# A change to a kernel

A Trainium2 kernel in raw Bass. Each change is traced through the code before it is run; then its result is given, and at the end why.

## The inputs

From the reference program:

~~~python
D_MODEL = 1024
BATCH = 1
SEQ = 512
DEPTH = 2
DEC_BATCH = 1
DEC_SEQ = 64
PAST_LEN = 128
CHUNK = 64
N_MIXERS = 2
N_POOL_LAYERS = (DEPTH + 1) // N_MIXERS
N_MLSTM_LAYERS = DEPTH // N_MIXERS
POOL_WINDOWS = (2, 4, 8, 16)
POOL_GROUPS = len(POOL_WINDOWS)
POOL_GROUP_WIDTH = D_MODEL // POOL_GROUPS
POOL_HIST = max(POOL_WINDOWS) - 1
MLSTM_HEADS = 4
MLSTM_DQK = D_MODEL // (2 * MLSTM_HEADS)
MLSTM_DV = D_MODEL // MLSTM_HEADS
MLSTM_QK = MLSTM_HEADS * MLSTM_DQK
MLSTM_V = MLSTM_HEADS * MLSTM_DV
MLSTM_IN = 2 * MLSTM_QK + 2 * MLSTM_V + 2 * MLSTM_HEADS
D_FF = 2816
EPS = 1e-6
kernel_name = 'pool_mlstm_macaron_stream_step'
_drawn_inputs = setup_inputs
def setup_inputs(seed: int = 0) -> dict:
    key = jax.random.key(seed)
    ks = jax.random.split(key, 24)
    f32 = jnp.float32
    def nrm(k, shape, scale):
        return jax.random.normal(k, shape, f32) * scale
    b_f = jnp.broadcast_to(jnp.linspace(3.0, 6.0, MLSTM_HEADS, dtype=f32), (N_MLSTM_LAYERS, MLSTM_HEADS))
    return {
        'x_prompt': nrm(ks[0], (BATCH, SEQ, D_MODEL), 1.0),
        'x_sample': nrm(ks[1], (DEC_BATCH, DEC_SEQ, D_MODEL), 1.0),
        'state_pool': nrm(ks[2], (N_POOL_LAYERS, DEC_BATCH, POOL_HIST, D_MODEL), 1.0),
        'state_mlstm_C': nrm(ks[3], (N_MLSTM_LAYERS, DEC_BATCH, MLSTM_HEADS, MLSTM_DV, MLSTM_DQK), 0.1),
        'state_mlstm_n': nrm(ks[4], (N_MLSTM_LAYERS, DEC_BATCH, MLSTM_HEADS, MLSTM_DQK), 0.1),
        'state_mlstm_m': nrm(ks[5], (N_MLSTM_LAYERS, DEC_BATCH, MLSTM_HEADS), 0.5),
        'norm_ffn1': 1.0 + nrm(ks[6], (DEPTH, D_MODEL), 0.05),
        'ffn1_w_in': nrm(ks[7], (DEPTH, D_MODEL, 2 * D_FF), D_MODEL ** -0.5),
        'ffn1_w_out': nrm(ks[8], (DEPTH, D_FF, D_MODEL), D_FF ** -0.5),
        'norm_mix': 1.0 + nrm(ks[9], (DEPTH, D_MODEL), 0.05),
        'pool_w': nrm(ks[10], (N_POOL_LAYERS, POOL_GROUPS, POOL_GROUP_WIDTH, POOL_GROUP_WIDTH), POOL_GROUP_WIDTH ** -0.5),
        'pool_b': nrm(ks[11], (N_POOL_LAYERS, D_MODEL), 0.02),
        'pool_scale': 1.0 + nrm(ks[12], (N_POOL_LAYERS, D_MODEL), 0.1),
        'mlstm_w_in': nrm(ks[13], (N_MLSTM_LAYERS, D_MODEL, MLSTM_IN), D_MODEL ** -0.5),
        'mlstm_b_i': nrm(ks[14], (N_MLSTM_LAYERS, MLSTM_HEADS), 0.1),
        'mlstm_b_f': b_f + nrm(ks[15], (N_MLSTM_LAYERS, MLSTM_HEADS), 0.1),
        'mlstm_norm': 1.0 + nrm(ks[16], (N_MLSTM_LAYERS, MLSTM_V), 0.05),
        'mlstm_w_out': nrm(ks[17], (N_MLSTM_LAYERS, MLSTM_V, D_MODEL), MLSTM_V ** -0.5),
        'norm_ffn2': 1.0 + nrm(ks[18], (DEPTH, D_MODEL), 0.05),
        'ffn2_w_in': nrm(ks[19], (DEPTH, D_MODEL, 2 * D_FF), D_MODEL ** -0.5),
        'ffn2_w_out': nrm(ks[20], (DEPTH, D_FF, D_MODEL), D_FF ** -0.5),
        'norm_final': 1.0 + nrm(ks[21], (D_MODEL,), 0.05),
    }
def setup_inputs(seed=0):
    import zlib
    import numpy as np
    out = dict(_drawn_inputs(seed))
    spreads = {}
    factors = {'state_mlstm_n': 8.0, 'state_mlstm_m': 8.0, 'mlstm_norm': 3.12}
    for name, (base, spread) in spreads.items():
        noise = np.random.default_rng([zlib.crc32(name.encode()), seed]).standard_normal(out[name].shape)
        drawn = base * np.exp(spread * noise) if base else spread * noise
        out[name] = __import__('jax').numpy.asarray(drawn.astype(out[name].dtype))
    for name, factor in factors.items():
        out[name] = (out[name] * factor).astype(out[name].dtype)
    return out
~~~

## The kernel

This version passes the check below. Parts that the changes do not touch are left out, as marked.

~~~python
import concourse.bass as bass
from concourse import mybir
P = 128
D_MODEL = 1024
DT = D_MODEL // P
SEQ, DEC_SEQ = 512, 64
TOK = SEQ + DEC_SEQ
HALF = TOK // 2
D_FF = 2816
# ... lines 10 to 17 stand in the diff
NB = SEQ // CH + 1
EPS = 1e-6
RING, RAW = 4, 2
U_IN, U_OUT = 2 * FT, 3 * DT
FFN_UNITS = U_IN + U_OUT
U_A = 0
U_POOL = U_A + FFN_UNITS
U_B = U_POOL + GROUPS
U_C = U_B + FFN_UNITS
U_M = U_C + FFN_UNITS
N_PROJ = 3 * DT
U_MOUT = U_M + 1 + N_PROJ
U_D = U_MOUT + DT
# ... lines 31 to 39 left out
def encoder_step(nc, a):
# ... lines 41 to 43 left out
    def sb(name, shape, dt=F32, at=None):
        size = 4
        for s in shape[1:]:
            size *= s
        offset = place[0] if at is None else at
        if at is None:
# ... lines 50 to 56 stand in the diff
    w_raw = sb("w_raw", [P, RAW, 8 * P])
    w_hi, w_lo = sb("w_hi", [P, RING, 8 * P], F32R), sb("w_lo", [P, RING, 8 * P], F32R)
    rstd = sb("rstd", [P, TOK])
    rows_at = place[0]
    tmp = sb("tmp", [P, 2, TOK])
    sumsq, sq = sb("sumsq", [P, TOK]), sb("sq", [P, TOK])
    gains = sb("gains", [P, 7, DT])
    vecs = sb("vecs", [P, 3, DT])
    pool_bs = sb("pool_bs", [P, DT])
    mean_w = sb("mean_w", [P, P])
# ... lines 67 to 74 stand in the diff
    mend = sb("mend", [P, 6, HEADS])
    w_write = sb("w_write", [P, NB, HEADS])
    carry = sb("carry", [P, 4, HEADS])
# ... lines 78 to 81 left out
    def over(name, shape):
        size = 4
        for s in shape[1:]:
            size *= s
        offset = cursor[0]
# ... lines 87 to 95 stand in the diff
    k_t = over("k_t", [P, HEADS, TOK])
    v_one = over("v_one", [P, NB, HEADS, DV + 1])
    k_w = over("k_w", [P, NB, HEADS, P])
    og = over("og", [P, DT, TOK])
    m_b = over("m_b", [P, HEADS, TOK])
# ... lines 101 to 108 stand in the diff
    def pair(b):
        return ps[:, b:b + 2, 0:HALF]
    def halves(ap):
        return ap.rearrange("p (h n) -> p h n", h=2)
    def f32(ap):
        return ap.bitcast(F32)
    sem = nc.alloc_semaphore
    raw_landed = [sem(f"raw_landed{s}") for s in range(RAW)]
    hi_split, lo_split, unit_used = sem("hi_split"), sem("lo_split"), sem("unit_used")
    x_landed = [sem(f"x_landed{j}") for j in range(DT)]
    gains_landed, consts_landed = sem("gains_landed"), sem("consts_landed")
    mean_made, consts_made = sem("mean_made"), sem("consts_made")
    x_ready = sem("x_ready")
    u_hi_ready, u_ready = sem("u_hi_ready"), sem("u_ready")
    sq_step, sumsq_ready = sem("sq_step"), sem("sumsq_ready")
    sq_last = sem("sq_last")
    norm_psum, norm_root, rstd_ready = sem("norm_psum"), sem("norm_root"), sem("rstd_ready")
# ... lines 126 to 128 left out
    class Ffn:
        def __init__(self, name, base, norm, u_base, w_in, w_out):
            self.base, self.norm, self.u_base, self.w_in, self.w_out = base, norm, u_base, w_in, w_out
            self.gate_scaled = sem(name + "_gate_scaled")
            self.silu_done = sem(name + "_silu_done")
            self.mul_done = sem(name + "_mul_done")
            self.psum_read = sem(name + "_psum_read")
# ... lines 136 to 149 stand in the diff
    proj_read = sem("proj_read")
    gate_abs, gate_exp, gate_log = sem("gate_abs"), sem("gate_exp"), sem("gate_log")
    rows_ready, enm_row = sem("rows_ready"), sem("enm_row")
    core_psum, dve_took, act_took = sem("core_psum"), sem("dve_took"), sem("act_took")
    ends_ready, factors_ready = sem("ends_ready"), sem("factors_ready")
# ... lines 155 to 159 left out
    var_ready, root_done, scale_ready, h_scaled = (
        sem("var_ready"), sem("root_done"), sem("scale_ready"), sem("h_scaled"))
    og_ready, u_free = sem("og_ready"), sem("u_free")
    y_psum, y_read, y_hi, y_lo = sem("y_psum"), sem("y_read"), sem("y_hi"), sem("y_lo")
    out_tile, out_pool = sem("out_tile"), sem("out_pool")
# ... lines 165 to 170 stand in the diff
               [("vt", 4), ("vt", 5), ("sk", 3)], [("vt", 6), ("sk", 4)], [("vt", 7)]]
    ITEM_AT = [sum(map(len, AFTER_V[:t])) for t in range(10)]
# ... lines 173 to 179 left out
    ROUNDS = [(0, 2, CH), (2, 4, CH), (4, 5, DEC_SEQ)]
# ... lines 181 to 184 left out
    with block as block:
        @block.sync
        def _(sp):
            def load(n, src, i=0, step=0):
                if n >= RAW:
                    sp.wait_ge(lo_split, n - RAW + 1 + step * i)
                sp.dma_start(w_raw[:, n % RAW, 0:src.shape[1]], src).then_inc(raw_landed[n % RAW], 16)
# ... lines 192 to 197 stand in the diff
                        slot = (f.base + s) % RAW
                        sp.dma_start(w_raw[:, slot, :], f.w_in[2 * i + s, :, :]) \
                            .then_inc(raw_landed[slot], 16)
                with sp.Fori(0, DT // 2) as i:
                    for jj in range(2):
                        k = 0
                        for s, size in enumerate(OUT_UNIT):
                            n = f.base + U_IN + 3 * jj + s
                            sp.wait_ge(lo_split, n - RAW + 1 + 6 * i)
                            sp.dma_start(w_raw[:, n % RAW, 0:size * P],
                                         f.w_out[2 * i + jj, :, k * P:(k + size) * P]) \
# ... lines 209 to 214 stand in the diff
            load_ffn(ffn_c)
            load(U_M, a["mlstm_gates"])
# ... lines 217 to 229 left out
            for j in (2, 3, 0, 4, 5, 1, 6, 7):
# ... lines 231 to 234 left out
                sp.dma_start(a["y"][:, j, :], x[:, j, :]).then_inc(stores, 16)
            sp.wait_ge(stores, 16 * DT)
        @block.gpsimd
        def _(pool):
            pool.memset(mean_w[:, :], 1.0 / D_MODEL).then_inc(mean_made, 1)
# ... lines 240 to 259 stand in the diff
                    pool.tensor_tensor(sumsq[:, :], x[:, j, :], x[:, j, :], ALU.mult).then_inc(sq_step, 1)
                    steps[0] += 1
# ... lines 262 to 272 left out
            def squares_after(norm, tiles=DT):
                pool.wait_ge(norm_psum, norm)
                for j in range(tiles):
                    pool.wait_ge(x_ready, DT * norm + j + 1)
                    square(j, tiles - 1)
# ... lines 278 to 319 stand in the diff
                pool.wait_ge(scale_ready, c // 2 + 1)
                pool.tensor_tensor(v_one[0:n, c, :, 0:DV], v_one[0:n, c, :, 0:DV],
# ... lines 322 to 325 left out
            for j in range(N_POOL_OUT):
                pool.wait_ge(rstd_copied, 1)
# ... lines 328 to 337 stand in the diff
                size = unit_blocks(n) * P
                if n >= U_END:
# ... lines 340 to 343 left out
                if n == U_M:
                    src = w_raw[:, n % RAW, 0:64].rearrange("p (k g c) -> p k g c", k=8, g=2)
                    dst = w_hi[:, n % RING, :].rearrange("p (k g c) -> p k g c", k=8, g=4)
                    act.activation(dst[:, :, 0:2, 0:4], src, ACT.Copy).then_inc(hi_split, 1)
                else:
# ... lines 349 to 355 stand in the diff
                act.activation(halves(rstd[:, :]), pair(6), ACT.Sqrt, bias=eps_col[:, :]) \
                    .then_inc(norm_root, 1)
            def last_square(norm):
                act.activation(warm[:, :], eps_col[:, :], ACT.Sqrt)
                act.wait_ge(sumsq_ready, norm + 1)
                act.wait_ge(x_ready, DT * (norm + 1))
                act.activation(sq[:, :], x[:, DT - 1, :], ACT.Square).then_inc(sq_last, 1)
            def root_cols(norm, n):
                act.wait_ge(norm_psum, norm + 1)
                act.activation(rms_col[:, 0:n], ps[:, 5, 0:n], ACT.Sqrt, bias=eps_col[:, :])
                act.activation(rms_col[0:DEC_SEQ, SAMPLE_COL:SAMPLE_COL + 1],
                               ps[0:DEC_SEQ, 5, SAMPLE_COL:SAMPLE_COL + 1], ACT.Sqrt,
                               bias=eps_col[0:DEC_SEQ, :]).then_inc(norm_root, 1)
# ... lines 369 to 400 left out
            act.wait_ge(gains_landed, 16)
            for j in range(DT):
                act.wait_ge(x_landed[j], 16)
# ... lines 404 to 443 stand in the diff
            ffn(ffn_c, 4)
            root(N_MIX)
# ... lines 446 to 492 left out
            for j in range(DT):
# ... lines 494 to 496 left out
                elif middle:
                    c = middle[1]
                    _, L = block_cols(c)
# ... lines 500 to 508 left out
                if j - 1 in BEFORE_ROOT:
# ... lines 510 to 512 left out
                    act.activation(hv[0:L, first:end, :], hv[0:L, first:end, :], ACT.Sqrt,
                                   scale=1.0 / DV, bias=eps_col[0:L, :]).then_inc(root_done, 1)
# ... lines 515 to 517 left out
            act.wait_ge(state_ready, NB)
            act.dma_start(a["c_prompt"], c_st[:, 2, :, :]).then_inc(c_out_done, 16)
# ... lines 520 to 526 stand in the diff
                if j < DT - 1:
                    act.wait_ge(u_free, j + 1)
                act.wait_ge(x_ready, 5 * DT + j + 1)
# ... lines 530 to 540 left out
        def _(dve):
            order = [0]
            def link(ins):
                order[0] += 1
                ins.then_inc(dve_order, 1)
                dve.wait_ge(dve_order, order[0])
            def lo(n, i=0):
# ... lines 548 to 551 left out
                if n == U_M:
                    src = w_raw[:, n % RAW, 0:64].rearrange("p (k g c) -> p k g c", k=8, g=2)
                    parts = [w[:, n % RING, :].rearrange("p (k g c) -> p k g c", k=8, g=4)[:, :, 0:2, 0:4]
                             for w in (w_hi, w_lo)]
                    dve.tensor_tensor(parts[1], src, f32(parts[0]), ALU.subtract).then_inc(lo_split, 1)
                else:
                    dve.tensor_tensor(w_lo[:, n % RING, 0:size], w_raw[:, n % RAW, 0:size],
# ... lines 559 to 566 stand in the diff
                dve.wait_ge(rstd_ready, norm + 1)
# ... lines 568 to 575 stand in the diff
                rstd_of(f.norm)
                def tile(t, i, ahead):
                    used = f.base + 2 * t + RING * i
                    dve.wait_ge(unit_used, used + 1)
# ... lines 580 to 609 left out
            dve.wait_ge(gains_landed, 16)
            for j in range(DT):
                dve.wait_ge(x_landed[j], 16)
# ... lines 613 to 670 stand in the diff
                .then_inc(proj_read, 1)
            last = dve.tensor_tensor(halves(r_a[:, :]), ps[0:4, 4:6, 0:HALF], halves(rstd[0:4, :]), ALU.mult)
            last.then_inc(proj_read, 1)
# ... lines 674 to 700 left out
            def item(kind, n, k):
# ... lines 702 to 706 left out
                elif kind == "mb" and n == HEADS - 1:
# ... lines 708 to 713 left out
                    dve.tensor_tensor(w_write[0:DEC_SEQ, 4, :], cols[0:DEC_SEQ, 36:40], mend[0:DEC_SEQ, 5, :],
                                      ALU.subtract)
                    dve.tensor_tensor(carry[:, 0:3, :], mend[:, 0:3, :], mend[:, 1:4, :], ALU.subtract)
# ... lines 717 to 722 stand in the diff
                        last = dve.scalar_tensor_tensor(probs[0:L, h, c0:c0 + L], m_b[0:L, h, c0:c0 + L],
                                                        cols[0:L, a0 + h:a0 + h + 1], later[0:L, 0:L],
                                                        ALU.subtract, ALU.max)
                    last.then_inc(expo_ready, 1)
# ... lines 727 to 744 left out
            def chunk(kind, c):
                _, L = block_cols(c)
# ... lines 747 to 782 left out
            for j in range(DT):
# ... lines 784 to 792 left out
                    variance(BEFORE_ROOT.index(j))
                if j - 1 in BEFORE_ROOT:
# ... lines 795 to 801 stand in the diff
                b = 4 + 2 * (j % 2)
                dve.wait_ge(y_psum, j + 1)
# ... lines 804 to 808 left out
                dve.scalar_tensor_tensor(tmp[:, j % 2, SEQ:TOK], ps[:, b + 1, 0:DEC_SEQ], vecs[:, 2, j:j + 1],
                                         og[:, j, SEQ:TOK], ALU.mult, ALU.mult).then_inc(y_read, 1)
                if j >= 1:
                    y_low(j - 1)
            y_low(DT - 1)
# ... lines 814 to 827 stand in the diff
            for c in range(NB):
                _, L = block_cols(c)
# ... lines 830 to 837 left out
        def _(pe):
            def block_mm(n, kk, k, bank, first, last):
                w_h, w_l = (w[:, n % RING, kk * P:(kk + 1) * P] for w in (w_hi, w_lo))
                m_h, m_l = k
                for p, (w, m) in enumerate(((w_h, m_h), (w_h, m_l), (w_l, m_h))):
                    for h in range(2):
                        mm = pe.matmul(ps[:, bank + h, 0:HALF], w, m[:, h * HALF:(h + 1) * HALF],
                                       start=first and p == 0, stop=last and p == 2)
                return mm
            def u_tile(k):
                return u_hi[:, k, :], u_lo[:, k, :]
            def project(n, bank, i=0, ready=None, base=0, middle=None, each=None):
                pe.wait_ge(lo_split, n + 1 + RING * i)
                for k in range(DT):
                    if ready is not None:
                        pe.wait_ge(ready, base + k + 1)
                    mm = block_mm(n, k, u_tile(k), bank, k == 0, k == DT - 1)
                    if k == DT - 1:
                        mm.then_inc(unit_used, 1)
                    elif each is not None:
                        mm.then_inc(each, 1)
                    if k == 3 and middle:
                        middle()
            def norm(n):
                pe.wait_ge(sumsq_ready, n + 1)
                for h in range(2):
                    mm = pe.matmul(ps[:, 6 + h, 0:HALF], mean_w[:, :], sumsq[:, h * HALF:(h + 1) * HALF],
                                   start=True, stop=True)
                mm.then_inc(norm_psum, 1)
            def norm_cols(n):
                pe.wait_ge(sumsq_ready, n + 1)
                pe.wait_ge(sq_last, {N_POOL: 1, N_FINAL: 1}[n])
                for c in range(NB):
                    c0, L = block_cols(c)
                    col = c if c < NB - 1 else SAMPLE_COL
                    pe.matmul(ps[0:L, 5, col:col + 1], sumsq[:, c0:c0 + L], mean_w[:, 0:1],
# ... lines 874 to 879 stand in the diff
                    if ahead:
                        ahead(k)
                    pe.wait_ge(ready, base + k + 1)
                    for s in range(2):
                        if k == 0:
                            pe.wait_ge(lo_split, n + s + 1)
                        mm = block_mm(n + s, k, u_tile(k), bank + 2 * s, k == 0, k == DT - 1)
# ... lines 887 to 906 stand in the diff
                        project(f.base + 2 * t, 4 * t, i)
                        project(f.base + 2 * t + 1, 4 * t + 2, i)
                with pe.Fori(0, DT // 4) as i:
                    for jj in range(4):
                        pe.wait_ge(f.psum_read, FT - 1)
                        pe.wait_ge(x_ready, DT * (f.norm + 1) + (4 * i + jj - 1 if jj else 3 * i))
                        k = 0
                        for s, size in enumerate(OUT_UNIT):
                            n = f.base + U_IN + 3 * jj + s
                            pe.wait_ge(lo_split, n + 1 + 3 * 4 * i)
                            for kk in range(size):
                                if jj == 0:
                                    pe.wait_ge(f.h_ready, k + 1)
                                mm = block_mm(n, kk, (h_hi[:, k, :], h_lo[:, k, :]), 2 * (jj % 2),
                                              k == 0, k == FT - 1)
                                k += 1
                            mm.then_inc(unit_used, 1)
            pe.wait_ge(mean_made, 1)
            for _ in range(18):
# ... lines 926 to 946 stand in the diff
                if g > 2:
# ... lines 948 to 1049 left out
            for c in range(NB):
# ... lines 1051 to 1053 left out
                while t < c0 + L:
                    h = t // HALF
                    e = min(c0 + L, (h + 1) * HALF)
                    mm = pe.matmul(ps[:, 6 + h, t - h * HALF:e - h * HALF], mean_w[0:L, :],
                                   diag[0:L, c, t - c0:e - c0], start=True, stop=True)
                    t = e
# ... lines 1060 to 1065 stand in the diff
    import numpy as np
    import concourse.bacc as bacc
# ... lines 1068 to 1076 left out
    gains = np.stack([f1[0], mx[0], f2[0], f1[1], mx[1], f2[1], np.asarray(norm_final)], 1)
    vecs = np.stack([np.asarray(v)[0] for v in (pool_b, pool_scale, mlstm_norm)], 1)
# ... lines 1079 to 1084 stand in the diff
        "gains": _tiles(gains).transpose(0, 2, 1),
        "vecs": _tiles(vecs).transpose(0, 2, 1),
# ... lines 1087 to 1120 left out
~~~

## The check

Each version is built for the chip and then run in the instruction-level simulator with its race detector on. The run must end, and the outputs must be finite and agree with the reference within bounds. A version can fail by a data race, a semaphore race, a deadlock, NaN or inf, wrong values, a read of memory that it has not written, or a refusal by the build. The simulator fills memory that was never written with NaN and refuses most reads of bytes that still belong to an earlier tile. The race detector takes semaphore waits and drains, with what follows from them, as order. Queue order serves between TensorE's matmuls and transposes, except in the row-tile case below; on another engine it does not order a compute instruction's write after an earlier compute instruction's read, whatever the distance. It also counts as data races, when nothing orders them, two engines on one PSUM bank and 32-partition quadrant, reads included; two matmuls from different row tiles of one tiling mode into one bank and quadrant; and two Pool instructions in which different Q7 cores both read or both write the same 16 partitions, the cores being counted from each operand's start partition. A wait on an engine's compute instruction covers its earlier compute instructions. Most reads of SBUF or PSUM bytes last written under another tensor's name are refused, padding included.

## Change 1, to the kernel above

~~~diff
--- before.py
+++ after.py
@@ -10,8 +10,7 @@
 FT = D_FF // P
 HIST = 15
 GROUPS = 4
-EXT = TOK + 2 * HIST
-PROMPT0, SAMPLE0 = HIST, HIST + SEQ + HIST
+IN, NEXT, START, LAST, BAND = 0, 128, 128 + HIST, 128 + 2 * HIST, 128 + 2 * HIST + DEC_SEQ
 HEADS = 4
 DV = 256
 CH = 128
@@ -50,7 +49,7 @@
             place[0] += (size + 31) // 32 * 32
         return nc.alloc_sbuf_tensor_at(name, shape, dt, offset=offset)
     x = sb("x", [P, DT, TOK])
-    u_hi, u_lo = sb("u_hi", [P, DT, TOK], F32R), sb("u_lo", [P, DT, TOK], F32R)
+    u_hi, u_lo = sb("u_hi", [P, DT, TOK + HIST], F32R), sb("u_lo", [P, DT, TOK + HIST], F32R)
     scratch = place[0]
     h_hi, h_lo = sb("h_hi", [P, FT, TOK], F32R), sb("h_lo", [P, FT, TOK], F32R)
     scratch_end = place[0]
@@ -67,8 +66,6 @@
     warm = sb("warm", [P, 1])
     rms_col = sb("rms_col", [P, 40])
     ident = sb("ident", [P, P])
-    later = sb("later", [P, P])
-    corr = sb("corr", [P, GROUPS, 16])
     eps_col, one_col = sb("eps_col", [P, 1]), sb("one_col", [P, 1])
     gate_b, m_first = sb("gate_b", [4, 2]), sb("m_first", [4, 1])
     cols = sb("cols", [P, 44])
@@ -87,9 +84,10 @@
         cursor[0] += (size + 31) // 32 * 32
         assert cursor[0] <= scratch_end, name
         return sb(name, shape, at=offset)
-    ext = over("ext", [P, DT, EXT])
-    win_a, win_p = over("win_a", [P, 2, 2, EXT]), over("win_p", [P, 2, 2, EXT])
+    z = over("z", [P, GROUPS, NB, 2 * P])
     pool_y = over("pool_y", [P, 2, TOK])
+    state = over("state", [P, 2, DT, HIST])
+    bands = sb("bands", [P, GROUPS, BAND], at=rows_at)
     cursor[0] = scratch
     q_t = over("q_t", [P, HEADS, TOK])
     junk = sb("junk", [P, DV], at=cursor[0])
@@ -101,8 +99,11 @@
     probs = over("probs", [P, HEADS, TOK])
     c_st = over("c_st", [P, 3, HEADS, DV + 1])
     sel = over("sel", [4, HEADS, P])
+    later = over("later", [P, P])
     cursor[0] = scratch
     diag = over("diag", [P, NB, P])
+    hist = sb("hist", [P, DT, HIST], at=scratch)
+    assert GROUPS * BAND <= 2 * TOK
     row = [sb(f"row{n}", [4, TOK], at=rows_at + n * TOK * 4) for n in range(4)]
     r_a, r_f, r_e, r_m = row
     ps = nc.alloc_psum_tensor("ps", [P, 8, 512], F32)
@@ -136,14 +137,14 @@
             self.h_hi_ready = sem(name + "_h_hi_ready")
             self.h_ready = sem(name + "_h_ready")
     ffn_a = Ffn("a", U_A, 0, 0, a["ffn1_in"][0], a["ffn1_out"][0])
-    ffn_b = Ffn("b", U_B, 2, 8, a["ffn2_in"][0], a["ffn2_out"][0])
-    ffn_c = Ffn("c", U_C, 3, 16, a["ffn1_in"][1], a["ffn1_out"][1])
-    ffn_d = Ffn("d", U_D, 5, 32, a["ffn2_in"][1], a["ffn2_out"][1])
+    ffn_b = Ffn("b", U_B, 2, 16, a["ffn2_in"][0], a["ffn2_out"][0])
+    ffn_c = Ffn("c", U_C, 3, 24, a["ffn1_in"][1], a["ffn1_out"][1])
+    ffn_d = Ffn("d", U_D, 5, 40, a["ffn2_in"][1], a["ffn2_out"][1])
     N_POOL, N_MIX, N_FINAL = 1, 4, 6
     N_POOL_OUT = 2
-    hist_landed, ext_zero, ext_scaled = sem("hist_landed"), sem("ext_zero"), sem("ext_scaled")
-    pool_win, pool_win_step = sem("pool_win"), sem("pool_win_step")
-    diff_ready, diff_hi, diff_lo = sem("diff_ready"), sem("diff_hi"), sem("diff_lo")
+    hist_hi, hist_lo, bands_landed = sem("hist_hi"), sem("hist_lo"), sem("bands_landed")
+    z_dve, z_act = sem("z_dve"), sem("z_act")
+    state_step, state_made = sem("state_step"), sem("state_made")
     pool_psum, pool_y_ready = sem("pool_psum"), sem("pool_y_ready")
     pool_out_done, m_out_done, c_out_done = sem("pool_out_done"), sem("m_out_done"), sem("c_out_done")
     state_landed, sel_made = sem("state_landed"), sem("sel_made")
@@ -165,6 +166,9 @@
     SAMPLE_COL = 39
     def block_cols(c):
         return c * CH, (CH if c < NB - 1 else DEC_SEQ)
+    def z_place(g, c, rows):
+        at = 2 * P * ((6, 7, 8, 9, 5)[c] if g % 2 else c)
+        return ps[0:rows, at // 512, at % 512:at % 512 + 2 * P]
     FIRST_UNITS = [0, 4, 6]
     AFTER_V = [[("cols", 0), ("mb", 0)], [("mb", 1), ("mb", 2)], [("mb", 3), ("vt", 0)],
                [("vt", 1), ("sk", 0)], [("vt", 2), ("sk", 1)], [("vt", 3), ("sk", 2)],
@@ -192,6 +196,9 @@
             def load_ffn(f, first=0):
                 for n in range(first):
                     load(f.base + n, f.w_in[n, :, :])
+                if first:
+                    for j in range(2, DT):
+                        sp.dma_start(x[:, j, :], a["x"][:, j, :]).then_inc(x_landed[j], 16)
                 with sp.Fori(first // 2, FT) as i:
                     for s in range(2):
                         sp.wait_ge(lo_split, f.base + s - RAW + 1 + 2 * i)
@@ -209,6 +216,8 @@
                                 .then_inc(raw_landed[n % RAW], 16)
                             k += size
             load_ffn(ffn_a, first=2)
+            sp.wait_ge(ffn_a.h_ready, FT)
+            sp.dma_start(bands[:, :, :], a["bands"]).then_inc(bands_landed, 16)
             for g in range(GROUPS):
                 load(U_POOL + g, a["pool_w"][g, :, :])
             load_ffn(ffn_b)
@@ -240,20 +249,14 @@
             pool.dma_start(vecs[:, :, :], a["vecs"]).then_inc(consts_landed, 16)
             pool.dma_start(gate_b[:, :], a["gate_b"]).then_inc(consts_landed, 16)
             pool.dma_start(m_first[:, :], a["state_m"]).then_inc(consts_landed, 16)
+            pool.dma_start(hist[:, :, :], a["pool_hist"]).then_inc(consts_landed, 16)
             pool.memset(eps_col[:, :], EPS)
             pool.memset(one_col[:, :], 1.0)
             pool.memset(ident[:, :], 0.0)
-            pool.memset(later[:, :], 0.0)
-            for g in range(GROUPS):
-                w = 2 << g
-                for t in range(w - 1):
-                    pool.memset(corr[:, g, t:t + 1], w / (t + 1.0))
             pool.memset(dd[:, :, :], 0.0).then_inc(consts_made, 1)
             pool.wait_ge(consts_made, 1)
             pool.affine_select(out=ident[:, :], in_=ident[:, :], compare_op=ALU.not_equal, fill=1.0,
-                               base=0, pattern=[[-1, P]], channel_multiplier=1)
-            pool.affine_select(out=later[:, :], in_=later[:, :], compare_op=ALU.is_ge, fill=1e30,
-                               base=0, pattern=[[1, P]], channel_multiplier=-1).then_inc(consts_made, 1)
+                               base=0, pattern=[[-1, P]], channel_multiplier=1).then_inc(consts_made, 1)
             steps = [0]
             def square(j, last=DT - 1):
                 if j == 0:
@@ -278,42 +281,32 @@
             for j in range(DT):
                 pool.wait_ge(x_landed[j], 16)
                 square(j)
-            squares_after(1)
-            g = GROUPS - 1
-            pool.wait_ge(norm_psum, 2)
-            pool.memset(ext[:, :, 0:HIST], 0.0).then_inc(ext_zero, 1)
-            pool.dma_start(ext[:, :, PROMPT0 + SEQ:SAMPLE0], a["pool_hist"]).then_inc(hist_landed, 16)
-            pool.wait_ge(ext_scaled, 1)
+            squares_after(1, DT - 1)
             pool.wait_ge(rstd_ready, N_POOL + 1)
-            for j in (2 * g, 2 * g + 1):
-                pool.tensor_tensor(ext[:, j, PROMPT0:PROMPT0 + SEQ], ext[:, j, PROMPT0:PROMPT0 + SEQ],
-                                   rstd[:, 0:SEQ], ALU.mult).then_inc(pool_win_step, 1)
-                pool.tensor_tensor(ext[:, j, SAMPLE0:EXT], ext[:, j, SAMPLE0:EXT],
-                                   rstd[:, SEQ:TOK], ALU.mult).then_inc(pool_win_step, 1)
-            pool.wait_ge(ext_zero, 1)
-            pool.wait_ge(hist_landed, 16)
-            pool.wait_ge(pool_win_step, 4)
-            src, width = ext[:, 2 * g:2 * g + 2, :], 1
-            for s in range(g + 1):
-                dst = win_p[:, s % 2, :, :]
-                lo = 2 * width - 1
-                add = pool.tensor_tensor(dst[:, :, lo:EXT], src[:, :, lo:EXT],
-                                         src[:, :, lo - width:EXT - width], ALU.add)
-                if s < g:
-                    add.then_inc(pool_win_step, 1)
-                    pool.wait_ge(pool_win_step, 5 + s)
-                else:
-                    add.then_inc(pool_win, 1)
-                src, width = dst, 2 * width
+            for s, end in enumerate((SEQ, TOK)):
+                pool.tensor_tensor(state[:, s, :, :], x[:, :, end - HIST:end],
+                                   rms_col[:, 4 + HIST * s:4 + HIST * (s + 1)].unsqueeze(1)
+                                   .to_broadcast([P, DT, HIST]), ALU.mult).then_inc(state_step, 1)
+            pool.wait_ge(state_step, 2)
+            for s in range(2):
+                last = pool.tensor_tensor(state[:, s, :, :], state[:, s, :, :],
+                                          gains[:, N_POOL, :].unsqueeze(2).to_broadcast([P, DT, HIST]), ALU.mult)
+            last.then_inc(state_made, 1)
+            pool.wait_ge(state_made, 1)
+            for s, name in enumerate(("pool_prompt", "pool_sample")):
+                pool.dma_start(a[name], state[:, s, :, :]).then_inc(pool_out_done, 16)
             squares_after(2)
             squares_after(3)
             squares_after(4)
             pool.wait_ge(norm_psum, N_MIX + 1)
+            pool.memset(later[:, :], 0.0)
             pool.memset(sel[:, :, :], 0.0).then_inc(sel_made, 1)
             pool.wait_ge(sel_made, 1)
             pool.affine_select(out=sel[:, :, :], in_=sel[:, :, :], compare_op=ALU.not_equal, fill=1.0,
                                base=0, pattern=[[-1, HEADS], [0, P]], channel_multiplier=1) \
                 .then_inc(sel_made, 1)
+            pool.affine_select(out=later[:, :], in_=later[:, :], compare_op=ALU.is_ge, fill=1e30,
+                               base=0, pattern=[[1, P]], channel_multiplier=-1)
             pool.memset(v_one[:, :, :, DV:DV + 1], 1.0).then_inc(sel_made, 1)
             for c in range(NB):
                 _, n = block_cols(c)
@@ -328,10 +321,9 @@
                 pool.tensor_tensor(x[:, j, :], tmp[:, j, :], rstd[:, :], ALU.mult).then_inc(out_pool, 1)
         @block.scalar
         def _(act):
-            for j in range(DT):
-                act.dma_start(x[:, j, :], a["x"][:, j, :]).then_inc(x_landed[j], 16)
-                if j == 0:
-                    act.dma_start(gains[:, :, :], a["gains"]).then_inc(gains_landed, 16)
+            act.dma_start(x[:, 0, :], a["x"][:, 0, :]).then_inc(x_landed[0], 16)
+            act.dma_start(gains[:, :, :], a["gains"]).then_inc(gains_landed, 16)
+            act.dma_start(x[:, 1, :], a["x"][:, 1, :]).then_inc(x_landed[1], 16)
             act.wait_ge(mean_made, 1)
             act.activation(warm[:, :], mean_w[:, 0:1], ACT.Copy)
             def hi(n, i=0):
@@ -349,7 +341,7 @@
                     act.activation(w_hi[:, n % RING, 0:size], w_raw[:, n % RAW, 0:size], ACT.Copy) \
                         .then_inc(hi_split, 1)
             def u_high(j, norm):
-                act.activation(u_hi[:, j, :], x[:, j, :], ACT.Copy, scale=gains[:, norm, j:j + 1]) \
+                act.activation(u_hi[:, j, 0:TOK], x[:, j, :], ACT.Copy, scale=gains[:, norm, j:j + 1]) \
                     .then_inc(u_hi_ready, 1)
             def root(norm):
                 act.wait_ge(norm_psum, norm + 1)
@@ -404,40 +396,43 @@
                 u_high(j, 0)
                 if j in FIRST_UNITS:
                     hi(FIRST_UNITS.index(j) + 1)
+            act.wait_ge(consts_landed, 64)
+            act.activation(u_hi[:, :, TOK:TOK + HIST], hist[:, :, :], ACT.Copy).then_inc(hist_hi, 1)
             act.wait_ge(consts_made, 2)
-            ffn(ffn_a, None)
-            root(N_POOL)
-            act.wait_ge(x_ready, 2 * DT)
-            for j in (DT - 2, DT - 1):
-                act.activation(ext[:, j, PROMPT0:PROMPT0 + SEQ], x[:, j, 0:SEQ], ACT.Copy,
-                               scale=gains[:, N_POOL, j:j + 1])
-                last = act.activation(ext[:, j, SAMPLE0:EXT], x[:, j, SEQ:TOK], ACT.Copy,
-                                      scale=gains[:, N_POOL, j:j + 1])
-            last.then_inc(ext_scaled, 1)
+            ffn(ffn_a, N_POOL)
+            last_square(N_POOL)
+            root_cols(N_POOL, 4 + 2 * HIST)
             def pool_out(g):
                 for m in range(2):
                     j = 2 * g + m
                     if m == 0:
-                        act.wait_ge(pool_psum, g + 1)
+                        act.wait_ge(pool_psum, 2 * g + 1)
                     else:
-                        act.wait_ge(unit_used, U_POOL + g + 1)
+                        act.wait_ge(pool_psum, 2 * g + 2)
                     if j >= 2:
                         act.wait_ge(x_ready, 2 * DT + j - 1)
-                    act.activation(halves(pool_y[:, m, :]), pair(2 * (j % 2)), ACT.Identity,
+                    act.activation(pool_y[:, m, 0:SEQ], ps[:, 6 + m, :], ACT.Identity,
+                                   scale=vecs[:, 1, j:j + 1], bias=pool_bs[:, j:j + 1])
+                    act.activation(pool_y[:, m, SEQ:TOK], ps[:, 5, P * m:P * m + DEC_SEQ], ACT.Identity,
                                    scale=vecs[:, 1, j:j + 1], bias=pool_bs[:, j:j + 1]) \
                         .then_inc(pool_y_ready, 1)
                 for m in range(2):
                     act.wait_ge(x_ready, 2 * DT + 2 * g + m + 1)
                     u_high(2 * g + m, 2)
                 hi(U_B + g)
+            act.wait_ge(rstd_ready, N_POOL + 1)
             for g in range(GROUPS):
-                act.wait_ge(diff_ready, g + 1)
-                act.activation(u_hi[:, 2 * g:2 * g + 2, :], tmp[:, :, :], ACT.Copy).then_inc(diff_hi, 1)
-                if g >= 1:
-                    pool_out(g - 1)
-            act.dma_start(a["pool_prompt"], ext[:, :, PROMPT0 + SEQ - HIST:PROMPT0 + SEQ]) \
-                .then_inc(pool_out_done, 16)
-            act.dma_start(a["pool_sample"], ext[:, :, EXT - HIST:EXT]).then_inc(pool_out_done, 16)
+                act.wait_ge(unit_used, U_POOL + g + 1)
+                for c in (2, 3):
+                    act.activation(z[:, g, c, :], z_place(g, c, P), ACT.Copy, scale=rms_col[:, c:c + 1])
+                act.activation(z[0:DEC_SEQ, g, 4, :], z_place(g, 4, DEC_SEQ), ACT.Copy,
+                               scale=rms_col[0:DEC_SEQ, SAMPLE_COL:SAMPLE_COL + 1])
+                act.activation(z[DEC_SEQ:DEC_SEQ + HIST, g, 4, :],
+                               z_place(g, 4, DEC_SEQ + HIST)[DEC_SEQ:DEC_SEQ + HIST, :], ACT.Copy) \
+                    .then_inc(z_act, 1)
+                if g >= 2:
+                    pool_out(g - 2)
+            pool_out(GROUPS - 2)
             pool_out(GROUPS - 1)
             act.wait_ge(pool_out_done, 32)
             ffn(ffn_b, 3)
@@ -520,7 +515,7 @@
             act.dma_start(a["c_sample"], c_st[:, 0, :, :]).then_inc(c_out_done, 16)
             for j in range(DT):
                 act.wait_ge(y_read, j + 1)
-                act.activation(u_hi[:, j, :], tmp[:, j % 2, :], ACT.Copy).then_inc(y_hi, 1)
+                act.activation(u_hi[:, j, 0:TOK], tmp[:, j % 2, :], ACT.Copy).then_inc(y_hi, 1)
             for j in range(DT - 1):
                 hi(U_MOUT + RING + j)
             for j in range(DT):
@@ -559,8 +554,8 @@
                                       f32(w_hi[:, n % RING, 0:size]), ALU.subtract).then_inc(lo_split, 1)
             def u_low(j, norm, count):
                 dve.wait_ge(u_hi_ready, count)
-                dve.scalar_tensor_tensor(u_lo[:, j, :], x[:, j, :], gains[:, norm, j:j + 1],
-                                         f32(u_hi[:, j, :]), ALU.mult, ALU.subtract).then_inc(u_ready, 1)
+                dve.scalar_tensor_tensor(u_lo[:, j, 0:TOK], x[:, j, :], gains[:, norm, j:j + 1],
+                                         f32(u_hi[:, j, 0:TOK]), ALU.mult, ALU.subtract).then_inc(u_ready, 1)
             def rstd_of(norm):
                 dve.wait_ge(norm_root, norm + 1)
                 dve.reciprocal(rstd[:, :], rstd[:, :]).then_inc(rstd_ready, 1)
@@ -568,8 +563,9 @@
             def rstd_cols(norm, n):
                 dve.wait_ge(norm_root, norm + 1)
                 dve.reciprocal(rms_col[:, 0:n], rms_col[:, 0:n])
-                link(dve.reciprocal(rms_col[0:DEC_SEQ, SAMPLE_COL:SAMPLE_COL + 1],
-                                    rms_col[0:DEC_SEQ, SAMPLE_COL:SAMPLE_COL + 1]))
+                dve.reciprocal(rms_col[0:DEC_SEQ, SAMPLE_COL:SAMPLE_COL + 1],
+                               rms_col[0:DEC_SEQ, SAMPLE_COL:SAMPLE_COL + 1]).then_inc(rstd_ready, 1)
+                dve.wait_ge(rstd_ready, norm + 1)
             def scaled(dst, bank):
                 return dve.tensor_tensor(halves(dst), pair(bank), halves(rstd[:, :]), ALU.mult)
             def ffn(f, next_norm, next_u):
@@ -613,58 +609,36 @@
                 u_low(j, 0, j + 1)
                 if j in FIRST_UNITS:
                     lo(FIRST_UNITS.index(j) + 1)
-            dve.wait_ge(consts_landed, 48)
+            dve.wait_ge(consts_landed, 64)
+            dve.wait_ge(hist_hi, 1)
+            dve.tensor_tensor(u_lo[:, :, TOK:TOK + HIST], hist[:, :, :], f32(u_hi[:, :, TOK:TOK + HIST]),
+                              ALU.subtract).then_inc(hist_lo, 1)
             dve.tensor_tensor(pool_bs[:, :], vecs[:, 0, :], vecs[:, 1, :], ALU.mult) \
                 .then_inc(x_ready, DT)
-            ffn(ffn_a, None, 0)
-            rstd_of(N_POOL)
-            dve.wait_ge(consts_made, 2)
+            ffn(ffn_a, N_POOL, 8)
+            rstd_cols(N_POOL, 4 + 2 * HIST)
             def pool_x(g):
                 for m in range(2):
                     j = 2 * g + m
                     dve.wait_ge(pool_y_ready, j + 1)
+                    if j == 0:
+                        dve.wait_ge(state_made, 1)
                     dve.tensor_tensor(x[:, j, :], x[:, j, :], pool_y[:, m, :], ALU.add).then_inc(x_ready, 1)
                 for m in range(2):
-                    u_low(2 * g + m, 2, DT + 2 * g + m + 1)
+                    u_low(2 * g + m, 2, 2 * DT + 2 * g + m + 1)
                 lo(U_B + g)
             for g in range(GROUPS):
-                w = 2 << g
-                if g < GROUPS - 1:
-                    for j in (2 * g, 2 * g + 1):
-                        dve.scalar_tensor_tensor(ext[:, j, PROMPT0:PROMPT0 + SEQ], x[:, j, 0:SEQ],
-                                                 gains[:, N_POOL, j:j + 1], rstd[:, 0:SEQ], ALU.mult, ALU.mult)
-                        last = dve.scalar_tensor_tensor(ext[:, j, SAMPLE0:EXT], x[:, j, SEQ:TOK],
-                                                        gains[:, N_POOL, j:j + 1], rstd[:, SEQ:TOK],
-                                                        ALU.mult, ALU.mult)
-                    link(last)
-                    if g == 0:
-                        dve.wait_ge(ext_zero, 1)
-                        dve.wait_ge(hist_landed, 16)
-                    src, width = ext[:, 2 * g:2 * g + 2, :], 1
-                    for s in range(g + 1):
-                        dst = win_a[:, s % 2, :, :]
-                        first = 2 * width - 1
-                        link(dve.tensor_tensor(dst[:, :, first:EXT], src[:, :, first:EXT],
-                                               src[:, :, first - width:EXT - width], ALU.add))
-                        src, width = dst, 2 * width
-                else:
-                    dve.wait_ge(pool_win, 1)
-                    src = win_p[:, g % 2, :, :]
-                head = src[:, :, PROMPT0:PROMPT0 + w - 1]
-                link(dve.tensor_tensor(head, head,
-                                       corr[:, g, 0:w - 1].unsqueeze(1).to_broadcast([P, 2, w - 1]), ALU.mult))
-                for t0, e0, n in ((0, PROMPT0, SEQ), (SEQ, SAMPLE0, DEC_SEQ)):
-                    last = dve.scalar_tensor_tensor(tmp[:, :, t0:t0 + n], src[:, :, e0:e0 + n], 1.0 / w,
-                                                    ext[:, 2 * g:2 * g + 2, e0:e0 + n], ALU.mult, ALU.subtract)
-                last.then_inc(diff_ready, 1)
-                dve.wait_ge(diff_hi, g + 1)
-                dve.tensor_tensor(u_lo[:, 2 * g:2 * g + 2, :], tmp[:, :, :], f32(u_hi[:, 2 * g:2 * g + 2, :]),
-                                  ALU.subtract).then_inc(diff_lo, 1)
-                if g >= 1:
-                    pool_x(g - 1)
+                dve.wait_ge(unit_used, U_POOL + g + 1)
+                for c in range(2):
+                    last = dve.tensor_scalar(z[:, g, c, :], z_place(g, c, P), rms_col[:, c:c + 1], None,
+                                             ALU.mult)
+                last.then_inc(z_dve, 1)
+                if g >= 2:
+                    pool_x(g - 2)
+            pool_x(GROUPS - 2)
             pool_x(GROUPS - 1)
-            ffn(ffn_b, 3, 16)
-            ffn(ffn_c, 4, 24)
+            ffn(ffn_b, 3, 24)
+            ffn(ffn_c, 4, 32)
             rstd_of(N_MIX)
             dve.wait_ge(unit_used, U_M + 1)
             dve.tensor_tensor(halves(r_f[:, :]), ps[32:36, 4:6, 0:HALF], halves(rstd[32:36, :]), ALU.mult) \
@@ -717,6 +691,8 @@
                     dve.tensor_tensor(carry[:, 3, :], mend[:, 4, :], mend[:, 5, :], ALU.subtract) \
                         .then_inc(ends_ready, 1)
                 elif kind == "sk":
+                    if n == 0:
+                        dve.wait_ge(sel_made, 3)
                     c0, L = block_cols(n)
                     a0 = 4 * n if n < NB - 1 else 36
                     for h in range(HEADS):
@@ -795,7 +771,7 @@
                     head_scale(BEFORE_ROOT.index(j - 1))
             def y_low(j):
                 dve.wait_ge(y_hi, j + 1)
-                dve.tensor_tensor(u_lo[:, j, :], tmp[:, j % 2, :], f32(u_hi[:, j, :]), ALU.subtract) \
+                dve.tensor_tensor(u_lo[:, j, 0:TOK], tmp[:, j % 2, :], f32(u_hi[:, j, 0:TOK]), ALU.subtract) \
                     .then_inc(y_lo, 1)
             dve.wait_ge(m_out_done, 32)
             for j in range(DT):
@@ -814,14 +790,14 @@
             for j in range(DT):
                 if j == DT - 1:
                     for jj in range(DT - 2):
-                        u_low(jj, 5, 4 * DT + jj + 1)
+                        u_low(jj, 5, 5 * DT + jj + 1)
                 dve.wait_ge(unit_used, U_MOUT + j + 1)
                 dve.tensor_tensor(halves(x[:, j, :]), halves(x[:, j, :]), pair(2 * (j % 2)), ALU.add) \
                     .then_inc(x_ready, 1)
                 if j < DT - 1:
                     lo(U_MOUT + RING + j)
             for j in (DT - 2, DT - 1):
-                u_low(j, 5, 4 * DT + j + 1)
+                u_low(j, 5, 5 * DT + j + 1)
             lo(U_MOUT + RING + DT - 1)
             ffn(ffn_d, None, 0)
             rstd_cols(N_FINAL, 4)
@@ -874,6 +850,11 @@
                               start=True, stop=False)
                     mm = pe.matmul(ps[0:L, 5, col:col + 1], sq[:, c0:c0 + L], mean_w[:, 0:1],
                                    start=False, stop=True)
+                if n == N_POOL:
+                    for s, end in enumerate((SEQ, TOK)):
+                        at = ps[:, 5, 4 + HIST * s:4 + HIST * (s + 1)]
+                        pe.matmul(at, mean_w[:, :], sumsq[:, end - HIST:end], start=True, stop=False)
+                        mm = pe.matmul(at, mean_w[:, :], sq[:, end - HIST:end], start=False, stop=True)
                 mm.then_inc(norm_psum, 1)
             def project_two(n, bank, ready, base, ahead=None):
                 for k in range(DT):
@@ -887,20 +868,23 @@
                         if k == DT - 1:
                             mm.then_inc(unit_used, 1)
             def ffn(f):
-                for t in range(2):
-                    if t == 0 and f.norm == 0:
-                        project_two(f.base, 0, u_ready, 0)
-                        norm(0)
-                        continue
-                    if t == 0:
-                        pe.wait_ge(x_ready, DT * (f.norm + 1) - 1)
-                    project(f.base + 2 * t, 4 * t, ready=u_ready if t == 0 else None, base=f.u_base)
-                    if t == 0:
-                        norm(f.norm)
-                        pe.wait_ge(x_ready, DT * (f.norm + 1))
-                    else:
-                        pe.wait_ge(norm_root, f.norm + 1)
-                    project(f.base + 2 * t + 1, 4 * t + 2)
+                if f is ffn_a:
+                    project_two(f.base, 0, u_ready, f.u_base)
+                    project(f.base + 2, 4)
+                    norm(f.norm)
+                elif f is ffn_b:
+                    project_two(f.base, 0, u_ready, f.u_base)
+                    norm(f.norm)
+                    project(f.base + 2, 4)
+                else:
+                    pe.wait_ge(x_ready, DT * (f.norm + 1) - 1)
+                    project(f.base, 0, ready=u_ready, base=f.u_base)
+                    norm(f.norm)
+                    pe.wait_ge(x_ready, DT * (f.norm + 1))
+                    project(f.base + 1, 2)
+                    project(f.base + 2, 4)
+                pe.wait_ge(norm_root, f.norm + 1)
+                project(f.base + 3, 6)
                 with pe.Fori(1, FT // 2) as i:
                     for t in range(2):
                         pe.wait_ge(f.psum_read, 2 * i + t - 1)
@@ -926,21 +910,57 @@
                 pe.matmul(ps[:, 7, 0:P], mean_w[:, :], mean_w[:, :], start=True, stop=True)
             pe.wait_ge(consts_made, 2)
             ffn(ffn_a)
-            pe.wait_ge(x_ready, 2 * DT)
-            norm(N_POOL)
-            for g in range(GROUPS):
+            def pool_project(g):
                 pe.wait_ge(lo_split, U_POOL + g + 1)
-                pe.wait_ge(diff_lo, g + 1)
+                pe.wait_ge(u_ready, DT + 2 * g + 2)
+                w_h, w_l = (w[:, (U_POOL + g) % RING, :] for w in (w_hi, w_lo))
+                if g >= 2:
+                    pe.wait_ge(z_dve, g - 1)
+                    pe.wait_ge(z_act, g - 1)
+                for c in range(NB):
+                    if g == 0 and c == NB - 1:
+                        pe.wait_ge(x_ready, 2 * DT)
+                    c0, L = block_cols(c)
+                    if c == NB - 1:
+                        L += HIST
+                    for k in range(2):
+                        u_h, u_l = (u[:, 2 * g + k, c0:c0 + L] for u in (u_hi, u_lo))
+                        for p, (u, w) in enumerate(((u_h, w_h), (u_h, w_l), (u_l, w_h))):
+                            mm = pe.matmul(z_place(g, c, L), u, w[:, 2 * P * k:2 * P * (k + 1)],
+                                           start=k == 0 and p == 0, stop=k == 1 and p == 2)
+                mm.then_inc(unit_used, 1)
+            def pool_windows(g):
+                pe.wait_ge(z_dve, g + 1)
+                pe.wait_ge(z_act, g + 1)
                 for m in range(2):
                     j = 2 * g + m
                     if j >= 2:
                         pe.wait_ge(pool_y_ready, j - 1)
-                    for k in range(2):
-                        mm = block_mm(U_POOL + g, 2 * k + m, u_tile(2 * g + k), 2 * (j % 2), k == 0, k == 1)
-                    mm.then_inc((pool_psum, unit_used)[m], 1)
+                    zs = [z[:, g, c, m * P:(m + 1) * P] for c in range(NB - 1)]
+                    pe.matmul(ps[:, 6 + m, 0:HIST], zs[0], bands[:, g, START:LAST], start=True, stop=True)
+                    pe.matmul(ps[:, 6 + m, HIST:CH], zs[0], bands[:, g, IN + HIST:NEXT], start=True, stop=True)
+                    for c in range(1, NB - 1):
+                        pe.matmul(ps[:, 6 + m, c * CH:(c + 1) * CH], zs[c], bands[:, g, IN:NEXT],
+                                  start=True, stop=False)
+                        pe.matmul(ps[:, 6 + m, c * CH:c * CH + HIST], zs[c - 1], bands[:, g, NEXT:START],
+                                  start=False, stop=True)
+                    rows = DEC_SEQ + HIST
+                    pe.matmul(ps[:, 5, P * m:P * m + DEC_SEQ], z[0:rows, g, NB - 1, m * P:(m + 1) * P],
+                              bands[0:rows, g, LAST:BAND], start=True, stop=True).then_inc(pool_psum, 1)
+            pe.wait_ge(x_ready, 2 * DT - 1)
+            pe.wait_ge(hist_lo, 1)
+            pool_project(0)
+            norm_cols(N_POOL)
+            pool_project(1)
+            pool_project(2)
+            pe.wait_ge(bands_landed, 16)
+            pool_windows(0)
+            pool_project(3)
+            for g in range(1, GROUPS):
+                pool_windows(g)
             ffn(ffn_b)
             ffn(ffn_c)
-            project(U_M, 4, ready=u_ready, base=3 * DT)
+            project(U_M, 4, ready=u_ready, base=4 * DT)
             norm(N_MIX)
             pe.wait_ge(x_ready, 5 * DT)
             for g in range(1, 9):
@@ -1060,6 +1080,20 @@
             mm.then_inc(spread, 1)
 def _tiles(v):
     return v.reshape((DT, P) + v.shape[1:]).swapaxes(0, 1)
+def _bands():
+    import numpy as np
+    bands = np.zeros((P, GROUPS, BAND), np.float32)
+    for g in range(GROUPS):
+        w = 2 << g
+        s, t = np.arange(P)[:, None], np.arange(P)[None, :]
+        inside = (s <= t) & (s > t - w)
+        bands[:, g, IN:NEXT] = inside / w - (s == t)
+        bands[:, g, NEXT:START] = (s > P + t[:, :HIST] - w) / w
+        bands[:, g, START:LAST] = (inside / np.minimum(t + 1, w) - (s == t))[:, :HIST]
+        bands[:DEC_SEQ, g, LAST:BAND] = bands[:DEC_SEQ, g, IN:IN + DEC_SEQ]
+        past = np.arange(-HIST, 0)[:, None]
+        bands[DEC_SEQ:DEC_SEQ + HIST, g, LAST:BAND] = (past > t[:, :DEC_SEQ] - w) / w
+    return bands
 def kernel(x_prompt, x_sample, state_pool, state_mlstm_C, state_mlstm_n, state_mlstm_m, norm_ffn1,
            ffn1_w_in, ffn1_w_out, norm_mix, pool_w, pool_b, pool_scale, mlstm_w_in, mlstm_b_i, mlstm_b_f,
            mlstm_norm, mlstm_w_out, norm_ffn2, ffn2_w_in, ffn2_w_out, norm_final):
@@ -1079,6 +1113,7 @@
     ins = {
         "x": _tiles(np.concatenate([np.asarray(x_prompt)[0], np.asarray(x_sample)[0]]).T),
         "pool_hist": _tiles(np.asarray(state_pool)[0, 0].T),
+        "bands": _bands(),
         "state_c": np.concatenate([np.asarray(state_mlstm_C)[0, 0].transpose(2, 0, 1),
                                    np.asarray(state_mlstm_n)[0, 0].T[:, :, None]], 2),
         "state_m": np.asarray(state_mlstm_m)[0, 0].reshape(HEADS, 1),
~~~

### Trace

1. The diff, in order.
 - Constants: `EXT` goes; `IN, NEXT, START, LAST, BAND` = 0, 128, 143, 158, 222.
 - `u_hi`, `u_lo` grow to 591 columns; `corr` goes; `later` moves into the overlay.
 - Overlay: `z`, `pool_y`, `state`; `bands` on `tmp`'s bytes; `hist` at `scratch`.
 - Unit bases 16, 24, 40; new semaphores; `z_place` over banks 0-4.
 - Sync: x tiles 2-7, then `bands`. Pool: `hist` DMA, 7-tile squares for norm 1, `state`, `later`.
 - ACT and DVE: `last_square(N_POOL)`, `root_cols`, `rstd_cols`, z copies, `pool_out`, `pool_x`.
 - PE: `norm_cols` gains 30 columns, a new `ffn` head, `pool_project`, `pool_windows`.
 - Host: `_bands`.

2. Space. The overlay, in bytes: q_t 9216, k_t 9216, v_one 20576, k_w 10240, og 18432, m_b 9216, probs 9216, c_st 12352, sel 2048, later 512. The sum is 101024, against h_hi plus h_lo = 101376, so it fits. Overall, u grows 960 and 768 leave, a net of +192. Printed tensors total 212256 (18432 + 37824 + 101376 + 8192 + 32768 + 2304 + 4608 + 4608 + 2144 small) against about 208 KiB. Lines 78 to 81 are left out, so about 600 bytes remain for them; the total cannot be decided here.

3. Is `hist` overwritten early? It lies on `h_hi`. ACT copies it and increments `hist_hi`. DVE waits for that, reads it, and only then starts `ffn_a`, whose products precede every h write. The four constant DMAs give 64, and both engines wait for 64. Closed.

4. `bands`: 4*222*4 = 3552 bytes, inside `tmp`'s 4608. Sync waits `ffn_a.h_ready` = 22, by which time the last gate tile has been consumed. PE waits `bands_landed` 16. The next `tmp` use comes after ffn_b's units, which are behind `pool_windows` on PE. Closed on the printed lines.

5. `later`: `memset(later)` stands ahead of sel's memset, whose increment Pool awaits. The select of `later` precedes the `v_one` memset, which brings `sel_made` to 3. DVE waits for 3 at item sk, n = 0. Closed by "wait_ge(sel_made, 3)".

6. Counts. u_ready: ffn_a 8, pool inputs 16, ffn_b 24, ffn_c 32, U_M 40. `pool_project(g)` waits 8+2g+2: 10 for g = 0, 16 for g = 3. `u_low(..., 2*DT + 2g + m + 1)` starts at 17. `rstd_cols` now increments `rstd_ready`: norm 1 gives 2, norm 6 gives 7, matching its waits. These agree.

7. `state`: Pool waits `rstd_ready` 2, which follows the DVE reciprocals, ACT's root and PE's `norm_psum`. Columns 4:19 and 19:34 of `rms_col` are written by `root_cols(N_POOL, 34)`. The in-place second multiply sits behind `state_step` 2. x tile 0 is changed only after DVE waits `state_made`; later tiles follow on the same queue. Closed.

8. Values. For c = 4, g even, the columns are 512:591, so 79 output rows; rows 64:79 hold raw history and are copied unscaled, as the old history was. Band window: g = 0, w = 2 gives 1/2 at s = t-1 and 1/2-1 at s = t. The next-block band at t = 0 has s > 126, so s = 127 with 1/2. START divides by min(t+1, w). The values agree. Matmul operands are F32R with F32R, or F32 with F32.

9. PSUM banks. Even g: c = 0..4 at 0, 256, 512, 768, 1024, banks 0, 0, 1, 1, 2. Odd g: slots 6, 7, 8, 9, 5, banks 3, 3, 4, 4, 2. So c = 4 of both parities lies in bank 2, at columns 0:256 and 256:512. Does anything keep PE's `pool_project(1)` off bank 2 while ACT copies `z_place(0, 4, 64)`? ACT waits `unit_used` U_POOL+1 and `rstd_ready` 2, which are `pool_project(0)` and `norm_cols`. `pool_project(1)` waits only `lo_split` and `u_ready`; its `z_act` wait is under `if g >= 2`. For g = 2 it waits `z_act` 1, which covers group 0 but not ACT's read of group 1 in bank 2. No printed line orders these pairs. The Trainium skill's PSUM page counts disjoint columns of one bank and quadrant as a collision. This is an open bank conflict.

10. `last_square`. `sq_last` is incremented once per call. Previously N_POOL used `root`, so the only use was the final norm, and PE's wait of 1 fitted it. Now ACT calls `last_square(N_POOL)`, bringing `sq_last` to 1. The final call brings it to 2. The wait, unchanged, is `pe.wait_ge(sq_last, {N_POOL: 1, N_FINAL: 1}[n])`. Is it met too soon at N_FINAL? Yes: it has been met since norm 1.

11. Does another wait order the final read of `sq`? `norm_cols(6)` also waits `sumsq_ready` 7, which Pool gives after tiles 0 to 6. ACT's Square waits the same 7 plus `x_ready` 56. The 56th increment is the DVE add of tile 7, after PE's last output matmul. PE meanwhile can issue `pe.matmul(..., sq[:, c0:c0 + L], ...)` at once. ACT's write of `sq` and PE's read of it have no edge. PE is likely to read first and miss tile 7's square. The final ACT section is left out, but the old wait of 1 required that call there.

12. The `ffn` head: `ffn_a` and `ffn_b` fill bank pairs 0-7; norm writes 6-7, root reads them, and `wait_ge(norm_root, ...)` stands before `project(f.base + 3, 6)`. Bank 5 is rewritten by `pool_windows(0)` only after `z_dve`, hence after the root read. Closed.

13. Weighing. The stale `sq_last` wait leaves a read and a write of `sq` unordered on every schedule. Bank 2 shared between PE writes and ACT reads is a second conflict of the same kind, met earlier. The wrong final norm would be a consequence. The forecast is a data race.

Verdict before the run: it fails with a data race (chance of passing: 4 in 100).

### Result

The version failed with a data race.

~~~text
PsumBankConflict: PSUM bank conflict (core 0): Activation READ(ps) and the earlier PE WRITE(ps) both use PSUM bank 2, partitions 0-31, and nothing orders them: the earlier instruction is PE instruction #3261 and engine Activation is only synchronized with PE instructions through #3232.
Prior Instruction I-4261 :  PE Matmult out=[dt.float32@ps_set+1280:[[4096, 79], [1, 256]]] in=[dt.float32r@w_lo_56_set+1280:[[4096, 128], [1, 256]], dt.float32r@u_hi_50_set+2285:[[4728, 128], [1, 79]]] start_tensor_calc=False stop_tensor_calc=False tile_size=(128, 128) tile_position=(0, 0) 
Current Instruction I-1081 : ACT Activation out=[dt.float32@z_79_set+1024:[[5120, 64], [1, 256]]] in=[dt.float32@ps_set+1024:[[4096, 64], [1, 256]], 0, dt.float32@rms_col_66_set+39:[[40, 64], [1, 1]], 0] func=ActivationFunctionType.Copy 
~~~

## Trying a fix

Step 9's bank 2 conflict: PE #3261 writes group 1 at +1280 while ACT reads group 0's 64 rows at +1024, synchronized through #3232. The last block needs `z_act` g. Bank 5 repeats the slip between `pool_windows` and `pool_out`; step 10's final `sq_last` wait is mended too.

~~~diff
--- before.py
+++ after.py
@@ -406,8 +406,5 @@
                 for m in range(2):
                     j = 2 * g + m
-                    if m == 0:
-                        act.wait_ge(pool_psum, 2 * g + 1)
-                    else:
-                        act.wait_ge(pool_psum, 2 * g + 2)
+                    act.wait_ge(pool_psum, 2 * g + 2)
                     if j >= 2:
                         act.wait_ge(x_ready, 2 * DT + j - 1)
@@ -843,5 +840,5 @@
             def norm_cols(n):
                 pe.wait_ge(sumsq_ready, n + 1)
-                pe.wait_ge(sq_last, {N_POOL: 1, N_FINAL: 1}[n])
+                pe.wait_ge(sq_last, {N_POOL: 1, N_FINAL: 2}[n])
                 for c in range(NB):
                     c0, L = block_cols(c)
@@ -924,4 +921,6 @@
                     if c == NB - 1:
                         L += HIST
+                        if g:
+                            pe.wait_ge(z_act, g)
                     for k in range(2):
                         u_h, u_l = (u[:, 2 * g + k, c0:c0 + L] for u in (u_hi, u_lo))
@@ -936,5 +935,5 @@
                     j = 2 * g + m
                     if j >= 2:
-                        pe.wait_ge(pool_y_ready, j - 1)
+                        pe.wait_ge(pool_y_ready, 2 * g)
                     zs = [z[:, g, c, m * P:(m + 1) * P] for c in range(NB - 1)]
                     pe.matmul(ps[:, 6 + m, 0:HIST], zs[0], bands[:, g, START:LAST], start=True, stop=True)
~~~

Group g's last block now follows ACT's read of group g-1 in bank 2. In bank 5, ACT reads after both window writes, and the next group's writes follow both `pool_y_ready` increments. These waits need only earlier projections and windows, so no cycle appears. `sq_last` reaches 2 if the left-out final section calls `last_square` once, as the old wait makes likely. Left-out `ffn` lines and a further hidden race remain the risk. Chance of passing: 80 in 100.

The patched version passed the check.

The run confirms that the patched version passes as a whole; it was not run on a chip. The patch cures the bank 2 fault. No run tested the bank 5 and `sq_last` hunks alone. The final ACT section is left out, but the run ended, so `sq_last` does reach the 2 that PE now waits for. The new `z_act` wait in `pool_project(1)` also needs `norm_cols(N_POOL)`, through `rstd_ready`, and not only earlier projections and windows; PE issues it earlier, so there is still no cycle. It gives up the overlap of ACT's `m == 0` read of bank 6 with PE's `m == 1` matmuls, in exchange for order in bank 5.

## Why change 1 failed

The deciding rule, from the check and the Trainium skill's PSUM page, is that accesses of two engines that nothing orders conflict on one PSUM bank and 32-partition quadrant, whatever the columns. Before the change each pool output tile had its own bank pair, `pair(2 * (j % 2))`, and `pool_y_ready` j - 1 guarded its reuse.

The same rule decides bank 5, where `pool_windows` puts m = 0 at columns 0:64 and m = 1 at 128:192. ACT read the first after `pool_psum` 2g+1 while PE could write the second.

For `sq_last` the rule is that a wait meant for a later increment must ask for a count that the earlier increments cannot reach alone. The added `last_square(N_POOL)` already satisfies a wait of 1 at `N_FINAL`.

By that skill page a chip would be harmed when the bank accesses overlap: an error is raised and reads can be wrong (not run).

The trace in hindsight. The forecast was right. Step 9 decided it: it names bank 2, group 0's ACT read and the `z_act` wait missing before g = 2. The second fault, steps 10 and 11, is `sq_last`; no run stopped at that race, and step 11 rests partly on the left-out final ACT section. The patched version waits for 2 there. Step 12 checked bank 5 against the root read and left out a third conflict, that of `pool_windows` with `pool_out`. The patched version orders it both ways, with `pool_psum` 2g+2 on ACT and `pool_y_ready` 2g on PE. No run stopped at that one either. The space doubt of step 2, about 600 bytes for hidden lines, is settled: the kernel was built.

To carry over. When PSUM blocks of successive groups are laid out by hand and another engine reads them, list the bank and the 32-partition quadrants of every block, and require that waits order the reader's access before each reuse of that bank and quadrant, even at other columns, or, where the reuse is at other columns, after the reuse's writes. Within one group list the blocks too, and require that waits order the reader's access either before such a reuse or after all of the group's writes to that bank and quadrant. When a second call increments a semaphore, recount every wait on it.
